# A change to a kernel

A Trainium2 kernel in raw Bass. Each change is traced through the code before it is run; then its result is given, and at the end why.

## The inputs

From the reference program:

~~~python
D_MODEL = 1024
BATCH = 1
SEQ = 1024
DEPTH = 2
DEC_BATCH = 8
DEC_SEQ = 16
PAST_LEN = 256
CHUNK = 64
META = 16
N_HEADS = 16
HEAD_DIM = 64
N_KV_A = 2
WINDOW = 128
WIN_CHUNKS = WINDOW // CHUNK
N_KV_B = 1
N_IDX_HEADS = 8
IDX_DIM = 64
TOPK_MAX = 256
Q_BLOCK = 128
D_FF = 2816
CONV_W = 3
NUM_BUCKETS = 32
MAX_DISTANCE = 128
EPS = 1e-6
N_A = (DEPTH + 1) // 2
N_B = DEPTH // 2
QKV_A = (N_HEADS + 2 * N_KV_A) * HEAD_DIM
QKV_B = (N_HEADS + 2 * N_KV_B) * HEAD_DIM
IN_B = QKV_B + N_IDX_HEADS * IDX_DIM + IDX_DIM + N_IDX_HEADS
SPLIT_B = (N_HEADS * HEAD_DIM, (N_HEADS + N_KV_B) * HEAD_DIM, QKV_B,
           QKV_B + N_IDX_HEADS * IDX_DIM, QKV_B + N_IDX_HEADS * IDX_DIM + IDX_DIM)
kernel_name = "hybrid_swa_sink_dsa_convffn_stream_step"
_drawn_inputs = setup_inputs
def setup_inputs(seed: int = 0) -> dict:
    key = jax.random.key(seed)
    ks = jax.random.split(key, 32)
    f32 = jnp.float32
    nbuf = min(WINDOW, PAST_LEN)
    def nrm(k, shape, scale=1.0):
        return jax.random.normal(k, shape, f32) * scale
    return {
        "x_prompt": nrm(ks[0], (BATCH, SEQ, D_MODEL)),
        "x_sample": nrm(ks[1], (DEC_BATCH, DEC_SEQ, D_MODEL)),
        "cache_meta_k_a": nrm(ks[2], (N_A, DEC_BATCH, META, N_KV_A, HEAD_DIM)),
        "cache_meta_v_a": nrm(ks[3], (N_A, DEC_BATCH, META, N_KV_A, HEAD_DIM)),
        "cache_win_k_a": nrm(ks[4], (N_A, DEC_BATCH, nbuf, N_KV_A, HEAD_DIM)),
        "cache_win_v_a": nrm(ks[5], (N_A, DEC_BATCH, nbuf, N_KV_A, HEAD_DIM)),
        "cache_meta_k_b": nrm(ks[6], (N_B, DEC_BATCH, META, N_KV_B, HEAD_DIM)),
        "cache_meta_v_b": nrm(ks[7], (N_B, DEC_BATCH, META, N_KV_B, HEAD_DIM)),
        "cache_k_b": nrm(ks[8], (N_B, DEC_BATCH, PAST_LEN, N_KV_B, HEAD_DIM)),
        "cache_v_b": nrm(ks[9], (N_B, DEC_BATCH, PAST_LEN, N_KV_B, HEAD_DIM)),
        "cache_kidx_b": nrm(ks[10], (N_B, DEC_BATCH, PAST_LEN, IDX_DIM)),
        "state_conv": nrm(ks[11], (DEPTH, DEC_BATCH, CONV_W - 1, D_FF)),
        "meta_tokens": nrm(ks[12], (META, D_MODEL)),
        "rpe_table": nrm(ks[13], (NUM_BUCKETS, N_HEADS), 0.5),
        "g_attn": 1.0 + nrm(ks[14], (DEPTH, D_MODEL), 0.01),
        "g_ffn": 1.0 + nrm(ks[15], (DEPTH, D_MODEL), 0.01),
        "g_final": 1.0 + nrm(ks[16], (D_MODEL,), 0.01),
        "w_qkv_a": nrm(ks[17], (N_A, D_MODEL, QKV_A), D_MODEL ** -0.5),
        "sinks_a": nrm(ks[18], (N_A, N_HEADS), 0.5),
        "w_o_a": nrm(ks[19], (N_A, N_HEADS * HEAD_DIM, D_MODEL), (N_HEADS * HEAD_DIM) ** -0.5),
        "w_in_b": nrm(ks[20], (N_B, D_MODEL, IN_B), D_MODEL ** -0.5),
        "w_o_b": nrm(ks[21], (N_B, N_HEADS * HEAD_DIM, D_MODEL), (N_HEADS * HEAD_DIM) ** -0.5),
        "w_gate": nrm(ks[22], (DEPTH, D_MODEL, D_FF), D_MODEL ** -0.5),
        "w_up": nrm(ks[23], (DEPTH, D_MODEL, D_FF), D_MODEL ** -0.5),
        "conv_w": nrm(ks[24], (DEPTH, CONV_W, D_FF), CONV_W ** -0.5),
        "conv_b": nrm(ks[25], (DEPTH, D_FF), 0.01),
        "w_down": nrm(ks[26], (DEPTH, D_FF, D_MODEL), D_FF ** -0.5),
    }
def setup_inputs(seed=0):
    import zlib
    import numpy as np
    out = dict(_drawn_inputs(seed))
    spreads = {}
    factors = {'g_attn': 2.943, 'g_ffn': 2.876, 'g_final': 5.714, 'sinks_a': 7.798, 'conv_b': 3.336}
    for name, (base, spread) in spreads.items():
        noise = np.random.default_rng([zlib.crc32(name.encode()), seed]).standard_normal(out[name].shape)
        drawn = base * np.exp(spread * noise) if base else spread * noise
        out[name] = __import__('jax').numpy.asarray(drawn.astype(out[name].dtype))
    for name, factor in factors.items():
        out[name] = (out[name] * factor).astype(out[name].dtype)
    return out
~~~

## The kernel

This version passes the check below. Parts that the changes do not touch are left out, as marked.

~~~python
from contextlib import ExitStack
import numpy as np
import concourse.bass as bass
from concourse import mybir
F32 = mybir.dt.float32
F32R = mybir.dt.float32r
I32 = mybir.dt.int32
I16 = mybir.dt.int16
U16 = mybir.dt.uint16
BF16 = mybir.dt.bfloat16
ALU = mybir.AluOpType
ACT = mybir.ActivationFunctionType
P = 128
D_MODEL = 1024
SEQ = 1024
META = 16
DEC_BATCH = 8
DEC_SEQ = 16
# ... lines 19 to 22 left out
HD = 64
# ... lines 24 to 32 left out
BIG = 1e30
KT = D_MODEL // P
FT = D_FF // P
SAMPLE = DEC_BATCH * DEC_SEQ
MAIN = META + SEQ
T = MAIN + SAMPLE + 2
NCH = 3
# ... lines 40 to 44 left out
BAND = 2 * P
FLEN = 384
SUB = DEC_BATCH * (2 + DEC_SEQ)
CW = META + BAND
# ... lines 49 to 79 left out
def build(nc, a, out):
    with ExitStack() as ctx:
        def sem(name):
            return ctx.enter_context(nc.semaphore(name))
# ... lines 84 to 104 left out
        ident = sb("ident", [P, P])
# ... lines 106 to 111 left out
        eps = sb("eps", [P, 1])
        cs = sb("conv_ctx", [P, FT, 18])
        sinkn = sb("sink_neg", [P, HEADS])
        small = sb("small", [P, 64])
# ... lines 116 to 124 left out
        R = rreg["rms_scale"]
# ... lines 126 to 145 left out
        x12 = region(
            2 * FULL,
            [("xh", [P, KT, T], F32R), ("xl", [P, KT, T], F32R)],
            [("x_in", [P, 9, D_MODEL], F32), ("m_in", [META, D_MODEL], F32)],
            [("ca", [P, HEADS // 2, 2 * CW], F32), ("vtok", [P, QT, P], F32), ("vmeta", [META, P], F32),
             ("ktok", [P, 3, P], F32), ("xa", [P, 3, 548], F32),
# ... lines 152 to 158 left out
        XH, XL = x12["xh"], x12["xl"]
        first = XL[:, :, META + 512:META + 512 + 288].bitcast(F32)
        x3 = region(
            FULL,
            [("q", [P, KT, T], F32)],
            [("crow", [20, 2, D_FF], F32), ("grow", [5, D_MODEL], F32), ("tab", [BUCKETS, HEADS], F32),
             ("bsel", [BUCKETS, FLEN], F32)],
            [("oh", [P, KT, T], F32R)],
            [("gu_hi", [P, 2, T], F32R), ("gu_lo", [P, 2, T], F32R), ("ctx_rows", [18, D_FF], F32)],
            [("rl2", [P, 1024], F32), ("rl3", [P, 1024], F32), ("kit_s", [P, DEC_BATCH, PAST], F32),
             ("ki_new", [P, 4, 2, P], F32), ("rl_s", [P, 4, 272], F32), ("skip_q", [P, 6 * T - 6208], F32),
# ... lines 170 to 173 left out
        x4 = region(
            4 * (3 * T + 1024) + 96,
            [("ga", [P, GA], F32), ("ac", [P, GA], F32), ("gb", [P, T], F32)],
            [("sq0", [P, T], F32), ("sq1", [P, T], F32), ("acc", [P, T], F32)],
            [("skip_t0", [P, T], F32), ("skip_t1", [P, T], F32), ("skip_t2", [P, T], F32), ("brow", [HEADS, FLEN], F32)],
            [("kt0", [P, T], F32), ("kt1", [P, T], F32), ("vf", [P, T], F32),
             ("kts_a", [P, 2, 160], F32), ("sbias_a", [P, 2, 160], F32), ("ri_a", [P, 2, 2, HD], F32)],
            [("skip_k", [P, 2 * T], F32), ("pta_v", [P, 2, 512], F32)],
            [("sbias_b", [P, 2, 288], F32), ("ptb_x", [P, 512], F32), ("skip_p1", [P, T - 1088], F32), ("skip_kt", [P, T], F32),
             ("xb2", [P, XBW], F32)],
            [("kit", [P, T], F32), ("kt2", [P, T], F32), ("ki_old", [P, 4, 2, P], F32),
             ("ki_spare", [P, T - 1024], F32), ("rl1", [P, 1024], F32)],
            [("skip_k0", [P, T], F32), ("kit2", [P, T], F32)],
# ... lines 187 to 193 left out
        with ExitStack() as st:
            ps = [psum(f"ps_gemm{i}", [P, NCH, 512], st) for i in range(2)]
        psum("ps_region", [P, 6 * 512])
        tb = [psum(f"ps_tr{i}", [P, 512]) for i in range(2)]
# ... lines 198 to 200 left out
        x_in = [sem(f"x_in{i}") for i in range(10)]
        dve_setup = sem("dve_setup")
        pe_tr = sem("pe_transposed")
        tr_out = [sem("tr_out_dve"), sem("tr_out_act")]
# ... lines 205 to 207 left out
        mm_done = sem("gemm_done")
        evac = [sem("gemm_out0"), sem("gemm_out1")]
        xh_done = sem("x_hi_done")
        xl_done = sem("x_lo_done")
# ... lines 212 to 217 stand in the diff
        ss_out = sem("square_mean_root_out")
        r_done = sem("rms_scale_done")
        rs_out = sem("final_roots_out")
# ... lines 221 to 233 left out
        for kind, c0, n in proj_a:
# ... lines 235 to 242 left out
        chunk_src = dict(enumerate(chunks))
        for i, (kind, c0, n) in enumerate(proj_b):
# ... lines 245 to 247 left out
        J_PA = 0
        J_WOA = J_PA + len(proj_a)
# ... lines 250 to 254 left out
        def last_job(c):
            def after_norm(base, i):
                return base + i
            if c < C_WOA:
                return after_norm(J_PA, c)
# ... lines 260 to 284 left out
        G_X = 21
# ... lines 286 to 555 left out
        def ffn_act(act, copy, l, j0):
            def tile(F, u, i, ju, jd):
# ... lines 558 to 563 left out
                copy(x3["gu_hi"][:, u, :], x4["gb"][:]).then_inc(guh_done, 1)
# ... lines 565 to 573 left out
        def ffn_dve(dve, l, j0):
# ... lines 575 to 609 left out
            def gate(F, u, j, i):
# ... lines 611 to 635 left out
            dve.memset(gb[:, T - 2:T], 0.0).then_inc(pad_ga, 1)
# ... lines 637 to 643 left out
            def take_ctx(gi0):
                for gi in (gi0, gi0 + 1):
# ... lines 646 to 648 left out
                    dve.tensor_copy(x3["ctx_rows"][:, 4 * gi * P:4 * gi * P + n], tb[g % 2][0:18, 0:n]).then_inc(tr_out[g % 2], 1)
# ... lines 650 to 723 left out
        def stream_bank(b):
            return po if b % 2 == 0 else tb[0]
# ... lines 726 to 734 left out
        def _(sp):
# ... lines 736 to 743 left out
            def load_ffn(l, c0):
                gate, up = a["w_gate"][l], a["w_up"][l]
# ... lines 746 to 748 left out
                for c, w, f in ((0, gate, 0), (1, up, 0), (2, gate, 1), (3, up, 1)):
                    one(c0 + c, w_cols(w, f * P, P), c0 + c - 1)
                with sp.Fori(0, FT // 2 - 1) as i:
                    f = 2 * i + 2
                    srcs = [gate[:, bass.ds(f * P, P)], None, None, up[:, bass.ds(f * P, P)],
                            gate[:, bass.ds(f * P + P, P)], up[:, bass.ds(f * P + P, P)]]
                    for k, src in enumerate(srcs):
# ... lines 756 to 763 left out
            def store_ctx(l, g0):
                sp.wait_ge(tr_out[0], (g0 + 7) // 2)
                sp.wait_ge(tr_out[1], (g0 + 6) // 2)
                rows = x3["ctx_rows"]
                sp.dma_start(out[11][l, 0], rows[0:2, :]).then_inc(ctx_out, 16)
                sp.dma_start(out[17][l].rearrange("b w f -> (b w) f"), rows[2:18, :]).then_inc(ctx_out, 16)
            sp.dma_start(ident[:], a["c_ident"]).then_inc(ident_in, 16)
# ... lines 771 to 780 stand in the diff
                sp.dma_start(x3["crow"][0:16, l, :], a["state_conv"][l].rearrange("b w f -> (b w) f")).then_inc(const_in, 16)
                sp.dma_start(x3["crow"][16:19, l, :], a["conv_w"][l]).then_inc(const_in, 16)
                sp.dma_start(x3["crow"][19:20, l, :], a["conv_b"][l:l + 1]).then_inc(const_in, 16)
# ... lines 784 to 799 left out
            sp.wait_ge(tr_out[1], 12)
            sp.dma_start(bias_dram.rearrange("h p f -> h p f"), x4["brow"][:].unsqueeze(1).to_broadcast([HEADS, P, FLEN])).then_inc(bias_out, 16)
            j = J_PA
# ... lines 803 to 827 left out
            sp.wait_ge(tr_out[0], (G_KV_A + 3) // 2 + (G_KV_A + 3) % 2)
            sp.wait_ge(tr_out[1], (G_KV_A + 4) // 2)
# ... lines 830 to 882 left out
            sp.wait_ge(mm_done, J_PB)
            sp.dma_start(x3["to_stream"][:], a["c_to_stream"]).then_inc(tos_in, 16)
            def load_ki(b):
# ... lines 886 to 892 stand in the diff
                load_w(c)
            sp.wait_ge(evac[J_PB % 2], J_PB // 2 + 1)
            sp.dma_start(x4["kit2"][64:128, :], x4["kit"][0:64, :]).then_inc(ki_dup, 16)
            for par in range(2):
                g = G_KI + par
                sp.wait_ge(tr_out[g % 2], g // 2 + 1)
# ... lines 899 to 923 left out
            for g in range(G_KV_B + 1, G_KV_B + 3):
                sp.wait_ge(tr_out[g % 2], g // 2 + 1)
            kvtok = hreg["kvtok"]
            for kv, (ip, im, isam) in enumerate(((6, 9, 14), (7, 10, 15))):
# ... lines 928 to 963 left out
            for c in range(C_WOB + 3, C_FFB):
                if c == C_WOB + 5:
                    sp.wait_ge(p_mul, 2 * NU)
                    for m in range(KT):
                        sp.dma_start(h[:, m, :], park_dram[:, m * T:(m + 1) * T]).then_inc(back[m], 16)
# ... lines 969 to 972 left out
            sp.dma_start(x12["gfin"][:], bass.AP(tensor=gf.tensor, offset=0, ap=[[0, P], [1, D_MODEL]])).then_inc(gf_in, 16)
            store_ctx(1, G_CTX_B)
            for tt in range(9):
                g = G_FIN + 9 + tt
                sp.wait_ge(tr_out[g % 2], g // 2 + 1)
                sp.wait_ge(fin_scaled, tt + 1)
                dst = out[0][0, P * tt:P * (tt + 1), :] if tt < 8 else out[1].rearrange("b t d -> (b t) d")
                sp.dma_start(dst, x12["yt"][:, tt, :]).then_inc(stores, 16)
# ... lines 981 to 983 left out
        def _(pool):
# ... lines 985 to 990 left out
                pool.tensor_tensor(wlo[c % 3][:, :, 0:n], raw[c % 2][:, :, 0:n],
                                   whi[c % 3][:, :, 0:n].bitcast(F32), ALU.subtract).then_inc(w_split, 1)
            def add_squares(m):
# ... lines 994 to 1002 stand in the diff
                    split(c)
                    if c in (c0 - 4, c0 - 2, c0):
                        add_one(m, c - c0 + 5)
# ... lines 1006 to 1021 left out
            def split_output(layer, i):
# ... lines 1023 to 1033 left out
                pool.tensor_tensor(dst(XL), o, dst(OH).bitcast(F32), ALU.subtract).then_inc(p_out, 1)
# ... lines 1035 to 1053 left out
            def add_stream_masks(i):
# ... lines 1055 to 1057 left out
                if b >= 0:
                    pool.wait_ge(mask_in, 16 * 8 * (b + 1))
                    pool.wait_ge(p_red, RED[1][STREAM_AT[b - 1]]["end"])
                    pool.tensor_tensor(rreg["comb_s"][:, :, 0:272], x4["sbias_b"][:, :, 0:272],
                                       hreg["mask_s"][:].unsqueeze(1).to_broadcast([P, 2, 272]), ALU.add).then_inc(p_comb, 1)
                else:
                    pool.tensor_copy(rreg["comb_s"][:, :, 256:272], x4["sbias_b"][:, :, 256:272]).then_inc(p_comb, 1)
            def add_masks(i):
# ... lines 1066 to 1077 left out
                if t == 0:
                    pool.tensor_copy(comb[:, BAND:BAND + 2 * META].rearrange("p (a n) -> p a n", a=2), two[:, :, P - META:P])
                    dst = comb[:, P:P + 320].rearrange("p (a n) -> p a n", a=2)[:, :, 0:P]
                    bias, mask = two[:, :, P:BAND], mask_b(0)[:, META:META + P]
                else:
                    dst = bass.AP(tensor=comb.tensor, offset=comb.offset, ap=[list(comb.ap[0]), [BAND + 2 * META, 2], [1, BAND]])
                    bias, mask = two, mask_b(t)[:, META + far_keys(t):META + far_keys(t) + BAND]
                pool.tensor_tensor(dst, bias, mask.unsqueeze(1).to_broadcast([P, 2, mask.shape[1]]), ALU.add).then_inc(p_comb, 1)
# ... lines 1086 to 1102 left out
            def scale_rows(i):
                j = J_PB + i
                pool.wait_ge(evac[j % 2], j // 2 + 1)
                dst = x4["kt2"][:] if i == 5 else q[:, i - 6, :]
# ... lines 1107 to 1113 stand in the diff
                pool.memset(m01[:], 0.0).then_inc(masks, 1)
                for c in range(6):
                    pool.memset(hreg["scm"][:, sc_off[c + 2]:sc_off[c + 2] + META], 0.0).then_inc(masks, 1)
# ... lines 1117 to 1121 left out
            for i, (kind, c0, n) in enumerate(proj_b):
# ... lines 1123 to 1125 left out
                if i == 4:
                    pool.wait_ge(tos_in, 16)
                    pool.wait_ge(wi_in, 16 * IDX_HEADS)
                    pool.tensor_tensor(x3["to_stream"][:], x3["to_stream"][:],
                                       x3["wi_rows"][:].unsqueeze(2).to_broadcast([P, DEC_BATCH, P]), ALU.mult).then_inc(tos_scaled, 1)
# ... lines 1131 to 1163 left out
        def _(pe):
            def tr_free(g):
                if g >= 2:
                    pe.wait_ge(tr_out[g % 2], g // 2)
            def gemm(c, j, x_hi, x_lo, n=P, gate=None, between=None, l=0, frees_low=False):
                pe.wait_ge(w_split, c + 1)
                if j >= 2:
                    pe.wait_ge(evac[j % 2], j // 2)
                wh, wl = whi[c % 3], wlo[c % 3]
                x0, ch = X0[l], CHL[l]
                if gate is not None:
                    for k in range(KT):
                        pe.wait_ge(xh_done, gate + k + 1)
                        for w in (wh, wl):
                            for m in range(NCH):
                                pe.matmul(ps[j % 2][0:n, m, 0:ch], w[:, k, 0:n], x_hi[:, k, x0 + m * ch:x0 + (m + 1) * ch],
                                          start=(k == 0 and w is wh), stop=False)
                    for k in range(KT):
                        pe.wait_ge(xl_done, low_count(gate // KT, k))
                        for m in range(NCH):
                            mm = pe.matmul(ps[j % 2][0:n, m, 0:ch], wh[:, k, 0:n], x_lo[:, k, x0 + m * ch:x0 + (m + 1) * ch],
                                           start=False, stop=(k == KT - 1))
                    mm.then_inc(mm_done, 1)
                    return
                for k in range(KT):
                    for w, x in ((wh, x_hi), (wh, x_lo), (wl, x_hi)):
                        for m in range(NCH):
                            mm = pe.matmul(ps[j % 2][0:n, m, 0:ch], w[:, k, 0:n], x[:, k, x0 + m * ch:x0 + (m + 1) * ch],
                                           start=(k == 0 and w is wh and x is x_hi), stop=(k == KT - 1 and w is wl))
                        if between is not None and x is x_lo:
                            between(k)
                        if frees_low and x is x_lo:
# ... lines 1196 to 1207 stand in the diff
                guh, gul = x3["gu_hi"], x3["gu_lo"]
                x0, ch = X0[m // 2], CHL[m // 2]
                gemm(c0, j0, XH, XL, gate=8 * m, l=m // 2)
                square_sum(m, G_END_A if m == 1 else G_END_B)
                for k in range(1, 4):
                    gemm(c0 + k, j0 + k, XH, XL, l=m // 2)
                def job(c, j, i, n_it):
# ... lines 1215 to 1219 left out
                    for k in range(KT):
                        for w, x in ((wh, XH), (wh, XL), (wl, XH)):
                            for m_ in range(NCH):
                                mm = pe.matmul(ps[j % 2][:, m_, 0:ch], w[:, k, :], x[:, k, x0 + m_ * ch:x0 + (m_ + 1) * ch],
                                               start=(k == 0 and w is wh and x is XH), stop=(k == KT - 1 and w is wl))
                    mm.then_inc(mm_done, 1)
                def down(c, j, i, f_done):
# ... lines 1227 to 1230 left out
                    for m_ in range(KT):
                        pe.wait_ge(evac[(j + m_) % 2], (j + m_) // 2 + 6 * i)
                        pe.nop(nofuse=True)
                        for u in range(2):
                            wh, wl = whi[(c + u) % 3], wlo[(c + u) % 3]
                            for w, x in ((wh, guh), (wh, gul), (wl, guh)):
                                for i_ in range(NCH):
# ... lines 1238 to 1291 left out
            def prompt(layer, lead, scores, keys, values, meta_values):
# ... lines 1293 to 1313 left out
                def products(g):
# ... lines 1315 to 1323 left out
                    bank, slot = out_bank(layer, i), pt_slot(layer, g["v"])
# ... lines 1325 to 1345 left out
                    if not layer and u["b"] is not None and u["b"] >= 0:
# ... lines 1347 to 1349 left out
                        for h in range(KV_A):
                            c = slice(HD * h, HD * (h + 1))
                            pe.matmul(bank[HD * r:HD * (r + 1), c], x12["sa_v"][:, s2, c], slot[:, HD * h:HD * (h + 1)],
                                      start=True, stop=False)
                            mm = pe.matmul(bank[HD * r:HD * (r + 1), c], x12["sa_vc"][:, s2, c],
# ... lines 1355 to 1375 left out
            for k in range(KT):
                mm = pe.transpose(tb[0][:, k * 5:(k + 1) * 5], x3["grow"][:, k * P:(k + 1) * P], ident[0:5, 0:5])
            mm.then_inc(pe_tr, 1)
            for g in range(1, G_X):
                tt, kk = divmod(g - 1, 2)
                if kk == 0:
                    pe.wait_ge(x_in[tt], 16)
                tr_free(g)
                for i in range(4):
                    k = 4 * kk + i
                    if tt < 9:
                        mm = pe.transpose(tb[g % 2][:, i * P:(i + 1) * P], x12["x_in"][:, tt, k * P:(k + 1) * P], ident[:])
                    else:
                        mm = pe.transpose(tb[g % 2][:, i * META:(i + 1) * META], x12["m_in"][:, k * P:(k + 1) * P], ident[0:META, 0:META])
                mm.then_inc(pe_tr, 1)
            def constants():
                pe.wait_ge(const_in, 16 * N_CONST)
                for l in range(2):
                    g = G_X + l
                    tr_free(g)
                    for f in range(FT):
                        mm = pe.transpose(tb[g % 2][:, f * 20:(f + 1) * 20], x3["crow"][:, l, f * P:(f + 1) * P], ident[0:20, 0:20])
                    mm.then_inc(pe_tr, 1)
# ... lines 1399 to 1412 stand in the diff
            pe.wait_ge(evac[j % 2], j // 2 + 1)
            for gi in range(2):
                g = G_KV_A + gi
                tr_free(g)
                for i in range(4):
                    mm = pe.transpose(tb[g % 2][:, i * P:(i + 1) * P], x4["vf"][:, cols(4 * gi + i)], ident[:])
# ... lines 1419 to 1421 left out
            pe.transpose(tb[g % 2][:, 0:P], x4["vf"][:, 0:P], ident[:])
            pe.transpose(tb[g % 2][:, P:2 * P], x4["vf"][:, MAIN:MAIN + SAMPLE], ident[:]).then_inc(pe_tr, 1)
            g = G_KV_A + 3
            tr_free(g)
            for i, c in enumerate((cols(QT - 1), slice(MAIN, MAIN + SAMPLE), slice(0, P))):
                for kv in range(KV_A):
                    mm = pe.transpose(tb[g % 2][:, i * P + kv * HD:i * P + (kv + 1) * HD], kt_a(kv)[64:128, c], ident[64:128, 64:128])
            mm.then_inc(pe_tr, 1)
            def keys_a(g):
# ... lines 1431 to 1434 left out
                for kv in range(KV_A):
                    d = slice(HD * kv, HD * (kv + 1))
                    for src, rows, c in ((x12["sa_k"], P, 0), (x12["sa_kc"], 32, P)):
                        for p in range(2):
                            mm = pe.matmul(tb[j % 2][HD * p:HD * (p + 1), 160 * kv + c:160 * kv + c + rows],
                                           src[0:rows, b % 2, d], ident[0:rows, 0:rows], start=True, stop=True)
# ... lines 1441 to 1474 left out
            pe.wait_ge(tr_out[0], (G_END_A + 1) // 2)
            pe.wait_ge(tr_out[1], G_END_A // 2)
# ... lines 1477 to 1483 left out
            for m_ in range(KT):
                gemm(C_WOA + m_, J_WOA + m_, OH, XL, frees_low=m_ == KT - 1)
            ffn(C_FFA, J_FFA, 1, 0, G_CTX_A)
# ... lines 1487 to 1493 stand in the diff
                tr_free(g)
                for i, tt in enumerate((range(0, 5), range(5, 9))[par]):
                    c = cols(tt) if tt < 8 else slice(MAIN, MAIN + SAMPLE)
                    mm = pe.transpose(tb[g % 2][:, 72 * i:72 * (i + 1)], x4["kit"][0:72, c], ident[0:72, 0:72])
                mm.then_inc(pe_tr, 1)
            def cached(b):
# ... lines 1500 to 1502 left out
                for i in range(2):
                    mm = pe.transpose(tb[g % 2][:, P * i:P * (i + 1)], ki_cached(b)[:, i, :], ident[:])
                mm.then_inc(pe_tr, 1)
            gemm(C_PB + 2, J_PB + 2, XH, XL, between=cached)
# ... lines 1507 to 1515 left out
            def mixed(j):
                m0, m1 = ((0, MIX), (MIX, MIXED))[j - J_MIX]
                def some(k):
                    if k == 0:
                        pe.wait_ge(evac[(j - 1) % 2], (j - 1) // 2 + 1)
                        if j == J_MIX:
                            pe.wait_ge(ki_dup, 16)
                            for g in (G_KIS + DEC_BATCH - 2, G_KIS + DEC_BATCH - 1):
                                pe.wait_ge(tr_out[g % 2], g // 2 + 1)
                    for m in range(m0 + k * (m1 - m0) // KT, m0 + (k + 1) * (m1 - m0) // KT):
                        index_chunk(m)
                gemm(C_PB + j - J_PB, j, XH, XL, between=some)
# ... lines 1528 to 1534 left out
            def stream_products(b):
                if b >= 2:
                    pe.wait_ge(ix_srelu, b - 1)
                bank = stream_bank(b)
# ... lines 1539 to 1564 left out
            for gi in range(3):
# ... lines 1566 to 1569 left out
                if gi:
                    pe.wait_ge(tr_out[(g - 1) % 2], (g - 1) // 2 + 1)
                for i in range(4 if gi < 2 else 2):
                    tt = 4 * gi + i
# ... lines 1574 to 1648 left out
            pe.wait_ge(tr_out[0], (G_END_B + 1) // 2)
            pe.wait_ge(tr_out[1], G_END_B // 2)
# ... lines 1651 to 1659 left out
            for m_ in range(KT):
                gemm(C_WOB + m_, J_WOB + m_, OH, XL, l=1, frees_low=m_ == KT - 1)
# ... lines 1662 to 1664 left out
            def turn_final(gi):
                g = G_FIN + gi
                kk, tt = divmod(gi, 9)
                c = cols(tt) if tt < 8 else slice(MAIN, MAIN + SAMPLE)
                tr_free(g)
                for i in range(4):
                    mm = pe.transpose(tb[g % 2][:, P * i:P * (i + 1)], h[:, 4 * kk + i, c], ident[:])
# ... lines 1672 to 1679 stand in the diff
                mm = pe.matmul(far[0][:, tt:tt + 1], x4["sq0"][:, c], mean_w[:, 0:1], start=False, stop=True)
            mm.then_inc(mm_done, 1)
            for gi in range(3, 18):
                turn_final(gi)
        def take_rows(eng, copy, g):
            eng.wait_ge(pe_tr, g + 1)
            bank = tb[g % 2]
            if g == 0:
                src, dst = bank[:, 0:40].rearrange("p (k n) -> p k n", k=KT), gT[:]
            elif g < G_X:
                tt, kk = divmod(g - 1, 2)
                if tt < 9:
                    c = cols(tt) if tt < 8 else slice(MAIN, MAIN + SAMPLE)
                    src, dst = bank[:, :].rearrange("p (k n) -> p k n", k=4), h[:, 4 * kk:4 * kk + 4, c]
                else:
                    src = bank[:, 0:4 * META].rearrange("p (k n) -> p k n", k=4)
                    dst = h[:, 4 * kk:4 * kk + 4, 0:META]
            elif g < G_X + 2:
                src, dst = bank[:, 0:20 * FT].rearrange("p (f n) -> p f n", f=FT), convT[:, g - G_X]
            else:
                src, dst = bank[0:HEADS, 0:FLEN], x4["brow"][:]
            copy(dst, src).then_inc(tr_out[g % 2], 1)
        def take_pair_probs(eng, copy, layer, g):
            j, bank, w = g["j"], tb[g["j"] % 2], g["w"]
            eng.wait_ge(p_tr, j + 1)
            if g["keys"] is not None:
# ... lines 1706 to 1709 left out
                copy(dst, bank[:, 0:w]).then_inc(p_ev[j % 2], 1)
# ... lines 1711 to 1717 left out
            copy(pt_slot(layer, v)[:, 0:w], bank[:, 0:w]).then_inc(p_ev[j % 2], 1)
        def take_kv_a(eng, copy, g):
            eng.wait_ge(pe_tr, g + 1)
            i = g - G_KV_A
            bank = tb[g % 2]
            if i < 2:
                ins = copy(x12["vtok"][:, 4 * i:4 * i + 4, :], bank[:, :].rearrange("p (k n) -> p k n", k=4))
            elif i == 2:
                copy(x12["vmeta"][:], bank[0:META, 0:P])
                ins = copy(rreg["vsam"][:], bank[:, P:2 * P])
            else:
                copy(x12["ktok"][:, 0:2, :], bank[:, 0:2 * P].rearrange("p (k n) -> p k n", k=2))
                ins = copy(x12["ktok"][0:META, 2, :], bank[0:META, 2 * P:3 * P])
            ins.then_inc(tr_out[g % 2], 1)
        @block.scalar
        def _(act):
            def copy(dst, src, scale=1.0):
                return act.activation(dst, src, ACT.Copy, scale=scale)
            def norm(m, j_prev):
                if m == 1:
# ... lines 1738 to 1758 stand in the diff
                    for g in gs:
                        if g["who"] == "act":
                            take_pair_probs(act, copy, layer, g)
                def probs(i, r):
# ... lines 1763 to 1767 left out
                    act.activation(x, x, ACT.Exp, bias=stat(0, i, r), scale=-1.0, accum_out=stat(1, i, r)).then_inc(p_exp, 1)
                def repeat_inverse(i):
# ... lines 1770 to 1772 left out
                    copy(inverse(layer, i), stat(2, i).unsqueeze(2).to_broadcast([P, 2, HD])).then_inc(p_wide, 1)
                for n in range(NU + LAG):
# ... lines 1775 to 1778 left out
                    part(parts[1])
                    if WIDE < n <= NU:
                        repeat_inverse(n - 1)
# ... lines 1782 to 1793 stand in the diff
            for g in range(G_KV_A, G_END_A):
                if g % 2:
                    take_kv_a(act, copy, g)
            prompt(0)
            norm(1, J_FFA)
            ffn_act(act, copy, 0, J_FFA)
            norm(2, J_PB)
            act.wait_ge(parked, 16)
            def take_cached(b):
                g = G_KIS + b
                act.wait_ge(pe_tr, g + 1)
                copy(x3["kit_s"][:, b, :], tb[g % 2][:, 0:PAST]).then_inc(tr_out[g % 2], 1)
# ... lines 1806 to 1824 left out
            def counts(view, cand_at, n_before):
                act.wait_ge(cand_new, cand_at)
                for k, c in enumerate(ACT_COLS):
# ... lines 1828 to 1831 left out
                    act.activation(out_, x, ACT.Sign, bias=candm[:, c:c + 1], scale=-1.0,
                                   accum_out=cnt[:, c:c + 1]).then_inc(act_cnt, 1)
            def take_projection(i):
                j = J_PB + i
                act.wait_ge(mm_done, j + 1)
                if i == 5:
                    copy(c3(x4["kt2"][:]), pse(j)).then_inc(evac[j % 2], 1)
                else:
                    copy(c3(q[:, i - 6, :]), pse(j), -HD ** -0.5).then_inc(evac[j % 2], 1)
            def take_kv_b(g):
# ... lines 1842 to 1844 left out
                copy(hreg["kvtok"][:, k:k + m, :], tb[1][:, 0:P * m].rearrange("p (k n) -> p k n", k=m)).then_inc(tr_out[g % 2], 1)
# ... lines 1846 to 1850 left out
            for n, (kind, j, view) in enumerate(steps):
# ... lines 1852 to 1856 left out
            prompt(1)
            norm(3, J_FFB)
            ffn_act(act, copy, 1, J_FFB)
# ... lines 1860 to 1866 stand in the diff
                y = x12["yt"][:, tt, 0:512]
                copy(y, y, rs_f[:, tt:tt + 1]).then_inc(fin_scaled, 1)
        @block.vector
        def _(dve):
            def copy(dst, src):
                return dve.tensor_copy(dst, src)
            def low_part(m, k):
                dve.wait_ge(xh_done, 8 * m + k + 1)
                g = gT[:, k, NORM_G[m]:NORM_G[m] + 1]
# ... lines 1876 to 1892 stand in the diff
                        if m == 3:
                            dve.wait_ge(back[k], 16)
                        residual(dve, (m - 1) // 2, j0 + k, k)
                    if k:
                        if m == 2:
                            low_part(m, k - 1)
                        if k < KT - 1 or m not in (1, 3):
                            add_square(m, k - 1)
# ... lines 1901 to 1904 left out
                if m in (1, 3):
                    add_square(m, KT - 2)
                    dve.wait_ge(xl_read, KT * (m // 2 + 1))
                    low_part(m, KT - 1)
                    add_square(m, KT - 1)
                if m < 4:
                    scale(m)
            def prompt(layer, reduce_far, reduce_near, between):
# ... lines 1913 to 1921 left out
                def part(gs):
                    for g in gs:
                        if g["who"] == "dve":
                            take_pair_probs(dve, copy, layer, g)
                        if finished(layer, g) is not None:
                            finish(finished(layer, g))
                for n in range(NU + LAG):
# ... lines 1929 to 1937 left out
                    if 1 <= n <= NU:
# ... lines 1939 to 1941 left out
                        dve.reciprocal(stat(2, n - 1), stat(1, n - 1)).then_inc(p_rinv, 1)
# ... lines 1943 to 1948 left out
                    between(n)
                for v in range(V_END[layer] - 2, V_END[layer]):
                    if BY_V[v]["last"]:
                        finish(BY_V[v]["u"])
# ... lines 1953 to 1965 stand in the diff
            for i, (kind, c0, _) in enumerate(proj_a):
                j = J_PA + i
                dve.wait_ge(mm_done, j + 1)
                src = pse(j)
                if kind == "k":
                    dve.tensor_tensor(c3(x4["kt0"][0:64, :]), src[0:64], c3(R[0:64, :]), ALU.mult)
                    ins = dve.tensor_tensor(c3(x4["kt1"][64:128, :]), src[64:128], c3(R[64:128, :]), ALU.mult)
                elif kind == "v":
                    ins = dve.tensor_tensor(c3(x4["vf"][:]), src, c3(R[:]), ALU.mult)
                else:
                    ins = dve.scalar_tensor_tensor(c3(q[:, c0 // P, :]), src, -HD ** -0.5, c3(R[:]), ALU.mult, ALU.mult)
                ins.then_inc(evac[j % 2], 1)
# ... lines 1978 to 1981 left out
            for g in range(G_KV_A, G_END_A):
                if g % 2 == 0:
                    take_kv_a(dve, copy, g)
# ... lines 1985 to 1987 left out
            dve.memset(OH[:, :, T - 2:T].bitcast(F32), 0.0).then_inc(pad_done, 1)
# ... lines 1989 to 2002 left out
            def reduce_a(i, r):
# ... lines 2004 to 2008 left out
                if u["b"] is not None:
                    bias = x4["sbias_a"][:, r, :] if u["b"] >= 0 else x4["sbias_a"][:, r, 128:144]
                    sink = srow[:, r, 2:3]
                else:
                    bias = ca[:, u["pr"], CW * r:CW * (r + 1)] if u["t"] else first[:, u["pr"], 144 * r:144 * (r + 1)]
                    sink = sinkn[:, 2 * u["pr"] + r:2 * u["pr"] + r + 1]
                dve.tensor_tensor_reduce(x_of(0, i)[:, a:b], far[r][:, o:o + w], bias, 1.0, sink, ALU.add, ALU.min,
                                         stat(0, i, r)).then_inc(p_red, 1)
            prompt(0, lambda i, r: None, reduce_a, mask_window)
# ... lines 2018 to 2024 stand in the diff
            dve.wait_ge(ctx_out, 32)
            def take_qi(i):
                j = J_PB + 1 + i
# ... lines 2028 to 2031 left out
                o = MAIN - 2 * CH
                dve.tensor_tensor(x3["qis"][:, :, i, :], src[:, 2, o:o + SAMPLE].rearrange("p (b t) -> p b t", b=DEC_BATCH),
                                  R[:, MAIN:MAIN + SAMPLE].rearrange("p (b t) -> p b t", b=DEC_BATCH), ALU.mult)
                dve.tensor_tensor(c3(dst[:]), pse(j), c3(R[:]), ALU.mult).then_inc(evac[j % 2], 1)
            take_qi(0)
            kitok = hreg["kitok"]
            for par in range(2):
# ... lines 2039 to 2041 left out
                src = tb[g % 2][:, 0:72 * n].rearrange("p (k c) -> p k c", k=n)
                dve.tensor_copy(kitok[:, 5 * par:5 * par + n, 0:HD], src[:, :, 0:HD])
                dve.tensor_scalar(kitok[:, 5 * par:5 * par + n, HD:], src[:, :, HD:], wi_scale, None, ALU.mult).then_inc(tr_out[g % 2], 1)
# ... lines 2045 to 2057 left out
            for g in (G_KI, G_KI + 1):
                dve.wait_ge(tr_out[g % 2], g // 2 + 1)
            for i, (n0, n1) in enumerate(((0, half // 2), (half // 2, 3 * half // 2))):
# ... lines 2061 to 2069 left out
            def F(o, n=7):
                return small[:, o:o + n]
# ... lines 2072 to 2075 left out
            def done(ins):
                ins.then_inc(srch, 1)
# ... lines 2078 to 2085 left out
            def counts(view, n_before, i=None, per=0):
                for k, c in enumerate(DVE_COLS):
# ... lines 2088 to 2090 left out
                    dve.tensor_scalar(unread[k % 2][:, 0:x.shape[1]], x, candm[:, c:c + 1], None, ALU.is_lt, ALU.add,
                                      accum_out=cnt[:, c:c + 1]).then_inc(cnt_done, 1)
                wait_at(dve, act_cnt, 3 * n_before + 3, 3 * per, i)
                wait_at(dve, cnt_done, 4 * n_before + 4, 4 * per, i)
            for c in range(6):
                ins = dve.memset(inadm[c], -BIG)
# ... lines 2097 to 2109 left out
            def flip(fill):
                for c in range(7):
                    x = search_cols(c)
                    ins = dve.tensor_scalar(x, x, sign[:, c:c + 1], None, ALU.mult)
                done(ins)
                for c in range(6):
                    ins = dve.memset(inadm[c], fill)
                done(ins)
            def bits(view, kind, top, rounds, unroll):
                for k in range(unroll + 1):
                    ins = dve.memset(bv[:, k:k + 1], 2.0 ** (top - k))
# ... lines 2121 to 2140 left out
            for c in range(7):
                ins = dve.scalar_tensor_tensor(low_kept(c), high_half(c), high[:, c:c + 1], low_half(c), ALU.is_equal, ALU.mult)
# ... lines 2143 to 2157 left out
            def mask_step(c, k, made):
# ... lines 2159 to 2167 left out
                elif k == 2:
                    dve.tensor_scalar(B, x, t1, None, ALU.is_gt, ALU.add, accum_out=cnt[:, c:c + 1]).then_inc(srch, 1)
# ... lines 2170 to 2181 left out
            def reduce_far_b(i, r):
                t = UNITS[i]["t"]
                F = far_keys(t)
# ... lines 2185 to 2193 left out
            def reduce_near_b(i, r):
# ... lines 2195 to 2199 left out
                if t is None:
                    bias = rreg["comb_s"][:, r, 0:w] if w > META else rreg["comb_s"][:, r, 256:272]
                    dve.tensor_tensor_reduce(x[:, w * r:w * (r + 1)], far[r][:, o:o + w], bias, 1.0, BIG, ALU.add, ALU.min,
# ... lines 2203 to 2220 left out
            def mask_between(n):
                if n == 2:
                    dve.memset(OH[:, :, T - 2:T].bitcast(F32), 0.0).then_inc(pad_done, 1)
# ... lines 2224 to 2230 left out
            for gi in range(18):
                g = G_FIN + gi
                kk, tt = divmod(gi, 9)
# ... lines 2234 to 2240 stand in the diff
                    dve.tensor_tensor(y, tb[g % 2][:], gain, ALU.mult).then_inc(tr_out[g % 2], 1)
                else:
                    dve.scalar_tensor_tensor(y, tb[g % 2][:], rs_f[:, tt:tt + 1], gain, ALU.mult, ALU.mult).then_inc(tr_out[g % 2], 1)
OUT_SHAPES = [
    (1, SEQ, D_MODEL), (DEC_BATCH, DEC_SEQ, D_MODEL),
# ... lines 2246 to 2252 left out
def kernel(**inputs):
# ... lines 2254 to 2263 left out
    out = [nc.dram_tensor(f"out_{i}", shape, F32, kind="ExternalOutput").ap() for i, shape in enumerate(OUT_SHAPES)]
# ... lines 2265 to 2267 left out
~~~

## The check

Each version is built for the chip and then run in the instruction-level simulator with its race detector on. The run must end, and the outputs must be finite and agree with the reference within bounds. A version can fail by a data race, a semaphore race, a deadlock, NaN or inf, wrong values, a read of memory that it has not written, or a refusal by the build. The simulator fills memory that was never written with NaN and refuses most reads of bytes that still belong to an earlier tile. The race detector takes semaphore waits and drains, with what follows from them, as order. Queue order serves between TensorE's matmuls and transposes, except in the row-tile case below; on another engine it does not order a compute instruction's write after an earlier compute instruction's read, whatever the distance. It also counts as data races, when nothing orders them, two engines on one PSUM bank and 32-partition quadrant, reads included; two matmuls from different row tiles of one tiling mode into one bank and quadrant; and two Pool instructions in which different Q7 cores both read or both write the same 16 partitions, the cores being counted from each operand's start partition. A wait on an engine's compute instruction covers its earlier compute instructions. Most reads of SBUF or PSUM bytes last written under another tensor's name are refused, padding included.

## Change 1, to the kernel above

~~~diff
--- before.py
+++ after.py
@@ -212,6 +212,13 @@
         xl_read = sem("o_lo_read_by_last_job")
         def low_count(m, k):
             return KT * m + k + 1
+        x_squared = sem("x_squares_summed")
+        x_root = sem("x_roots_done")
+        x_inv = sem("x_inverse_roots_done")
+        x_spread = sem("x_inverse_roots_spread")
+        x_scale = sem("x_scale_out")
+        x_r = small[:, 44:54]
+        X_TILES = ((0, 1, 2, 3), (4, 5, 6, 7), (8, 9))
         sq_done = sem("square_done")
         acc_done = sem("squares_added")
         ss_done = sem("square_mean_done")
@@ -771,10 +778,10 @@
             sp.dma_start(x3["grow"][0:2], a["g_attn"]).then_inc(gains_in, 16)
             sp.dma_start(x3["grow"][2:4], a["g_ffn"]).then_inc(gains_in, 16)
             sp.dma_start(x3["grow"][4:5], a["g_final"].rearrange("(a d) -> a d", a=1)).then_inc(gains_in, 16)
+            sp.dma_start(x12["m_in"][:], a["meta_tokens"]).then_inc(x_in[9], 16)
             for tt in range(QT):
                 sp.dma_start(x12["x_in"][:, tt, :], a["x_prompt"][0, P * tt:P * (tt + 1), :]).then_inc(x_in[tt], 16)
             sp.dma_start(x12["x_in"][:, 8, :], a["x_sample"].rearrange("b t d -> (b t) d")).then_inc(x_in[8], 16)
-            sp.dma_start(x12["m_in"][:], a["meta_tokens"]).then_inc(x_in[9], 16)
             for c in range(2):
                 load_w(c)
             for l in range(2):
@@ -886,7 +893,7 @@
                 src = a["cache_kidx_b"][0, b].rearrange("(a p) d -> p a d", p=P)
                 for p in range(2):
                     sp.dma_start(ki_cached(b)[:, :, HD * p:HD * (p + 1)], src).then_inc(ki_in[b], 16)
-            sp.wait_ge(ss_done, 9)
+            sp.wait_ge(ss_done, 6)
             for b in range(DEC_BATCH):
                 load_ki(b)
             for c in range(C_PB + 3, C_PB + 5):
@@ -994,9 +1001,9 @@
                 for k in range(1, KT, 2):
                     add_one(m, k)
             def add_one(m, k):
-                pool.wait_ge(sq_done, 8 * m + k + 1)
+                pool.wait_ge(sq_done, 8 * (m - 1) + k + 1)
                 if k > 1:
-                    pool.wait_ge(acc_done, 7 * m + k - 1)
+                    pool.wait_ge(acc_done, 7 * (m - 1) + k - 1)
                 pool.tensor_tensor(x4["acc"][:], x4["acc"][:], x4["sq0"][:], ALU.add).then_inc(acc_done, 1)
             def split_ffn(c0, m):
                 for c in range(c0 - 5, c0 + 4):
@@ -1107,7 +1114,7 @@
                 pool.tensor_tensor(dst, dst, R[:], ALU.mult).then_inc(p_scaled, 1)
             def set_masks_b():
                 pool.wait_ge(parked, 16)
-                pool.wait_ge(sq_done, 24)
+                pool.wait_ge(sq_done, 16)
                 pool.wait_ge(xl_done, low_count(2, KT - 1))
                 pool.wait_ge(ix_sum, DEC_BATCH)
                 m01 = hreg["m01"]
@@ -1196,12 +1203,12 @@
                             mm.then_inc(xl_read, 1)
                 mm.then_inc(mm_done, 1)
             def square_sum(m, g):
-                pe.wait_ge(acc_done, 7 * (m + 1))
+                pe.wait_ge(acc_done, 7 * m)
                 pe.wait_ge(tr_out[0], (g + 1) // 2)
                 pe.wait_ge(tr_out[1], g // 2)
                 for i in range(NCH):
                     if i == 2:
-                        pe.wait_ge(ss_out, 3 * m + 1)
+                        pe.wait_ge(ss_out, 3 * m - 2)
                     pe.matmul(tb[i % 2][:, 0:CH], mean_w[:], x4["acc"][:, i * CH:(i + 1) * CH],
                               start=True, stop=True).then_inc(ss_done, 1)
             def ffn(c0, j0, m, gu0, g_ctx):
@@ -1399,14 +1406,25 @@
                 g = G_X + 2
                 tr_free(g)
                 pe.matmul(tb[g % 2][0:HEADS, 0:FLEN], x3["tab"][:], x3["bsel"][:], start=True, stop=True).then_inc(pe_tr, 1)
-            def squares_between(k):
-                if k == 6:
-                    square_sum(0, G_X)
+            def spread_x_scale():
+                pe.wait_ge(x_inv, 1)
+                pe.wait_ge(tr_out[0], (G_X + 1) // 2)
+                pe.wait_ge(tr_out[1], G_X // 2)
+                for n, tiles in enumerate(X_TILES):
+                    if n == 2:
+                        pe.wait_ge(x_scale, 1)
+                    for i, tt in enumerate(tiles):
+                        w = META if tt == 9 else P
+                        mm = pe.matmul(tb[n % 2][:, P * i:P * i + w], x_r[0:w, tt:tt + 1].to_broadcast([w, P]), ident[0:w, 0:w],
+                                       start=True, stop=True)
+                    mm.then_inc(x_spread, 1)
             pe.wait_ge(dve_setup, 1)
             for i, (kind, _, n) in enumerate(proj_a):
-                gemm(i, J_PA + i, XH, XL, n, gate=0 if i == 0 else None, between=squares_between if i == 1 else None)
+                gemm(i, J_PA + i, XH, XL, n, gate=0 if i == 0 else None)
+                if i == 0:
+                    spread_x_scale()
                 if i == 1:
-                    pe.wait_ge(ss_out, 3)
+                    pe.wait_ge(x_scale, 3)
                     constants()
             pe.wait_ge(kdup, 32)
             j = J_PA + 1
@@ -1487,7 +1505,7 @@
             gemm(C_PB, J_PB, XH, XL, HD + IDX_HEADS, gate=16)
             square_sum(2, G_KI)
             gemm(C_PB + 1, J_PB + 1, XH, XL)
-            pe.wait_ge(ss_out, 9)
+            pe.wait_ge(ss_out, 6)
             pe.wait_ge(evac[J_PB % 2], J_PB // 2 + 1)
             for par in range(2):
                 g = G_KI + par
@@ -1672,8 +1690,8 @@
                 mm.then_inc(pe_tr, 1)
             for gi in range(3):
                 turn_final(gi)
-            pe.wait_ge(acc_done, 7 * 4 + 6)
-            pe.wait_ge(sq_done, 8 * 5)
+            pe.wait_ge(acc_done, 7 * 3 + 6)
+            pe.wait_ge(sq_done, 8 * 4)
             for tt in range(9):
                 c = cols(tt) if tt < 8 else slice(MAIN, MAIN + SAMPLE)
                 pe.matmul(far[0][:, tt:tt + 1], x4["acc"][:, c], mean_w[:, 0:1], start=True, stop=False)
@@ -1738,21 +1756,20 @@
                     act.wait_ge(stores, 16 * 22)
                 def high_part(k):
                     copy(XH[:, k, :], h[:, k, :], gT[:, k, NORM_G[m]:NORM_G[m] + 1]).then_inc(xh_done, 1)
-                if m == 0:
-                    for k in range(KT):
-                        high_part(k)
                 for k in range(KT):
                     if m:
                         j = j_prev - KT + k
                         act.wait_ge(evac[j % 2], j // 2 + 1)
-                    if 0 < m < 4:
+                    if m < 4:
                         high_part(k)
+                    if m == 0:
+                        continue
                     dst = x4["acc"] if k == 0 else x4["sq0"] if k % 2 else x4["sq1"]
                     if k >= 3:
-                        act.wait_ge(acc_done, 7 * m + k - 2)
+                        act.wait_ge(acc_done, 7 * (m - 1) + k - 2)
                     act.activation(dst[:], h[:, k, :], ACT.Square).then_inc(sq_done, 1)
-                for i in range(NCH if m < 4 else 0):
-                    act.wait_ge(ss_done, 3 * m + i + 1)
+                for i in range(NCH if 0 < m < 4 else 0):
+                    act.wait_ge(ss_done, 3 * (m - 1) + i + 1)
                     act.activation(R[:, i * CH:(i + 1) * CH], tb[i % 2][:, 0:CH], ACT.Sqrt, bias=eps[:, 0:1]).then_inc(ss_out, 1)
             def prompt(layer):
                 def part(gs):
@@ -1782,12 +1799,34 @@
                     if n < NU:
                         probs(n, 1)
                     part(parts[2])
-            for g in range(1, G_X, 2):
-                take_rows(act, copy, g)
+            act.wait_ge(dve_setup, 4)
+            act.activation(small[:, 54:55], eps[:, 0:1], ACT.Sqrt, bias=eps[:, 0:1])
+            for n, tt in enumerate((9, 0, 1, 2, 3, 4, 5, 6, 7, 8)):
+                w = META if tt == 9 else P
+                x = x12["m_in"][:] if tt == 9 else x12["x_in"][:, tt, :]
+                act.wait_ge(x_in[tt], 16)
+                if n >= 2:
+                    act.wait_ge(x_squared, n - 1)
+                act.activation(x4["sq1" if n % 2 else "sq0"][0:w, 0:D_MODEL], x, ACT.Square,
+                               accum_out=x_r[0:w, tt:tt + 1]).then_inc(x_squared, 1)
+                if tt == 8:
+                    take_rows(act, copy, 18)
+            act.wait_ge(x_squared, 10)
+            act.activation(x_r, x_r, ACT.Sqrt, bias=eps[:, 0:1], scale=1.0 / D_MODEL).then_inc(x_root, 1)
             act.wait_ge(tr_out[0], (G_X + 1) // 2)
             act.wait_ge(tr_out[1], G_X // 2)
             act.wait_ge(dve_setup, 3)
             norm(0, 0)
+            for n, tiles in enumerate(X_TILES):
+                act.wait_ge(x_spread, n + 1)
+                bank = tb[n % 2]
+                if n < 2:
+                    c0 = META + 4 * P * n
+                    ins = copy(R[:, c0:c0 + 4 * P], bank[:])
+                else:
+                    copy(R[:, MAIN:MAIN + SAMPLE], bank[:, 0:P])
+                    ins = copy(R[:, 0:META], bank[:, P:P + META])
+                ins.then_inc(x_scale, 1)
             for g in range(G_X, G_LOAD):
                 take_rows(act, copy, g)
             act.wait_ge(mm_done, J_WOA)
@@ -1860,7 +1899,7 @@
             norm(4, J_FIN)
             act.wait_ge(mm_done, J_FIN + 1)
             act.activation(rs_f[:], far[0][:, 0:9], ACT.Sqrt, bias=eps[:, 0:1]).then_inc(rs_out, 1)
-            act.wait_ge(r_done, 13)
+            act.wait_ge(r_done, 10)
             for tt in range(9):
                 g = G_FIN + tt
                 act.wait_ge(tr_out[g % 2], g // 2 + 1)
@@ -1876,17 +1915,17 @@
                 dve.scalar_tensor_tensor(XL[:, k, :], h[:, k, :], g, XH[:, k, :].bitcast(F32),
                                          ALU.mult, ALU.subtract).then_inc(xl_done, 1)
             def add_square(m, k):
-                if k and (k % 2 == 0 or m == 0 or (m in (1, 3) and k == KT - 1)):
-                    dve.wait_ge(sq_done, 8 * m + k + 1)
+                if k and (k % 2 == 0 or (m in (1, 3) and k == KT - 1)):
+                    dve.wait_ge(sq_done, 8 * (m - 1) + k + 1)
                     if k > 1:
-                        dve.wait_ge(acc_done, 7 * m + k - 1)
+                        dve.wait_ge(acc_done, 7 * (m - 1) + k - 1)
                     dve.tensor_tensor(x4["acc"][:], x4["acc"][:], x4["sq1" if k % 2 == 0 else "sq0"][:], ALU.add).then_inc(acc_done, 1)
             def scale(m):
                 for i in range(NCH):
-                    dve.wait_ge(ss_out, 3 * m + i + 1)
+                    dve.wait_ge(ss_out, 3 * (m - 1) + i + 1)
                     r = R[:, i * CH:(i + 1) * CH]
                     dve.reciprocal(r, r).then_inc(r_done, 1)
-                dve.wait_ge(r_done, 3 * (m + 1))
+                dve.wait_ge(r_done, 3 * m)
             def add_and_norm(m, j0):
                 for k in range(KT + 1):
                     if k < KT:
@@ -1953,13 +1992,18 @@
             dve.memset(mean_w[:], 1.0 / D_MODEL).then_inc(dve_setup, 1)
             dve.memset(h[:, :, T - 2:T], 0.0).then_inc(dve_setup, 1)
             dve.memset(eps[:], EPS).then_inc(dve_setup, 1)
-            for g in range(0, G_X, 2):
-                take_rows(dve, copy, g)
+            dve.memset(x_r, 1.0).then_inc(dve_setup, 1)
+            dve.memset(R[:, T - 2:T], 1.0).then_inc(dve_setup, 1)
+            for g in range(G_X):
+                if g != 18:
+                    take_rows(dve, copy, g)
             for k in range(KT):
                 low_part(0, k)
-            for k in range(KT):
-                add_square(0, k)
-            scale(0)
+                if k == 1:
+                    dve.wait_ge(x_root, 1)
+                    dve.reciprocal(x_r, x_r).then_inc(x_inv, 1)
+            dve.wait_ge(dve_setup, 5)
+            dve.wait_ge(x_scale, 3)
             dve.wait_ge(const_in, 16 * N_CONST)
             dve.tensor_tensor(sinkn[:], row15, sinkn[:], ALU.subtract).then_inc(s_srow, 1)
             dve.tensor_tensor(srow[:, :, 2], srow[:, :, 1], srow[:, :, 0], ALU.subtract).then_inc(s_srow, 1)
@@ -2018,7 +2062,7 @@
             add_and_norm(1, J_WOA)
             ffn_dve(dve, 0, J_FFA)
             add_and_norm(2, J_PB - KT)
-            dve.wait_ge(sq_done, 24)
+            dve.wait_ge(sq_done, 16)
             dve.wait_ge(mm_done, J_PB + 1)
             dve.tensor_tensor(c3(x4["kit"][0:72, :]), pse(J_PB)[0:72], c3(R[0:72, :]), ALU.mult).then_inc(evac[J_PB % 2], 1)
             dve.wait_ge(parked, 16)
@@ -2234,7 +2278,7 @@
                 if gi == 3:
                     dve.wait_ge(rs_out, 1)
                     dve.reciprocal(rs_f[:], rs_f[:]).then_inc(r_done, 1)
-                    dve.wait_ge(r_done, 13)
+                    dve.wait_ge(r_done, 10)
                 dve.wait_ge(pe_tr, g + 1)
                 y, gain = x12["yt"][:, tt, 512 * kk:512 * (kk + 1)], x12["gfin"][:, 512 * kk:512 * (kk + 1)]
                 if kk == 0:
~~~

### Trace

1. Hunks in order.
- New semaphores x_squared, x_root, x_inv, x_spread and x_scale; x_r = small[:, 44:54]; X_TILES.
- The m_in DMA is issued before x_in.
- SP: ss_done 9→6. Pool: sq_done and acc_done bases 8m→8(m-1) and 7m→7(m-1); set_masks_b 24→16.
- PE: square_sum bases lowered; squares_between replaced by spread_x_scale (tb[0], tb[1]); later waits 9→6, 34→27, 40→32.
- ACT: norm(0) makes only high parts. Row squares go to sq0/sq1 with sums in x_r, then a root, then copies of tb into R. Of the g below 21, ACT takes only g=18.
- DVE: two memsets added (x_r, the R pad); takes every g below 21 but 18; reciprocal of x_r after low_part(0,1); waits x_scale 3; counts lowered.

2. Shapes. T = 16+1024+128+2 = 1170, so MAIN = 1040 and the pad is 1168:1170. R copies: n=0 covers 16:528, n=1 covers 528:1040, n=2 covers 1040:1168 and 0:16. The last two columns come from `dve.memset(R[:, T - 2:T], 1.0)`, closed for DVE's own reads by `dve.wait_ge(dve_setup, 5)`. All 1170 columns are written under R's name.

3. Squares. ACT waits dve_setup 4, so h's pad, eps and x_r are set; x_r is fourth of five increments from one engine. n=0 is tt=9: rows 0:16 of m_in into sq0, sum in x_r[0:16, 9]. n=1 is tt=0 into sq1. n=2 reuses sq0 after x_squared >= 1. n=9 (tt=8) goes to sq1 after x_squared >= 8, which covers n=7. Each is 1024 of 1170 columns. Every write-after-write is ordered.

4. Root. `act.wait_ge(x_squared, 10)` precedes an in-place Sqrt over 128 rows and 10 columns. Are rows 16:128 of column 9 written? The memset gave them 1.0, so nothing is NaN. Value: sqrt(sum/1024 + eps), then DVE's reciprocal after x_root: the wanted root-mean-square scale. The table warm-up reads eps and writes column 54, outside x_r.

5. Can XH overwrite x_in too soon? ACT writes XH after x_squared 10 and after tr_out 11 and 10, so its own reads and PE's transposes are over. DVE writes XL, which overlaps m_in, only after xh_done, which follows the same waits.

6. Mixed incrementers on tr_out[0]. PE before g=18 waits tr_out[0] >= 9: g=0..16, all DVE. ACT's take of g=18 waits pe_tr 19 and brings 10. PE before g=20 waits 10; DVE takes g=20 with pe_tr 21 and brings 11. The increments at this handover are chained, so no wait can be met by another one. For tr_out[1], g=1..19 are ten, all DVE. ACT's write of h[:, 4:8, MAIN:MAIN+128] reaches DVE through xh_done, and DVE's own h writes reach its low parts the same way, since ACT waited on tr_out before high_part. Bank conflict: ACT reads tb[0] for g=18 while DVE reads tb[1] for g=17 or 19. Different banks.

7. Deadlock trial. ACT's squares need DMAs and dve_setup only. g=18 needs PE, which needs DVE's takes up to 17; DVE stands before nothing of ACT's until g=20. The x_root increment precedes norm(0). DVE does low parts 0 and 1, meets x_root, does x_inv, then low parts 2..7. PE's gated job 0 needs 8 high and 8 low parts, then x_inv 1. ACT waits x_spread after norm(0); PE gives it after job 0. At n=2 PE waits x_scale 1, which ACT gives after n=0. DVE then waits x_scale 3. PE's job 1 has no evac wait (j < 2). No cycle.

8. Spread product. lhsT is x_r[0:w, tt:tt+1] broadcast to [w,128] with step 0, rhs is ident[0:w,0:w]; out[m,c] = x_r[c]. Both are fp32 in SBUF and the output is at most 128 columns. Bank n=0 gets 512 columns, exactly one. Each start=True clears bits and not data, as the Trainium skill's PSUM page states, and nothing accumulates across tiles. At n=2 a 128-row and a 16-row matmul share tb[0]; they are not two row tiles of one mode. A step-0 weight column lies inside the fast-load range, which fp32 does not use anyway.

9. Bank reuse. PE waits tr_out 11 and 10 before tb. n=2 rewrites tb[0] after x_scale 1. constants() writes g=21 in tb[1] after `pe.wait_ge(x_scale, 3)`. ACT's second n=2 copy carries the increment and covers the first. Closed.

10. x4 overlay. DVE's writes of kt0, kt1 and vf overlay sq0 and sq1. DVE has met x_root, behind all ten squares. brow starts at 3T, past them. acc is no longer written at m=0; norm(1) writes it whole at k=0 before any add.

11. Counts. Norms 1..4 give sq_done 8 each: after norm 2, 16; at the end 32. acc_done is 7 per norm: 21+6 = 27. ss_out and ss_done: 3 and 6 after norms 1 and 2. square_sum(1): `3 * m - 2` = 1, the first Sqrt. scale(1) waits ss_out 1..3 and r_done 3; scale(3) reaches 9, and the final reciprocal makes 10. add_one at m=1, k=5: sq_done 6, acc_done 4, the old event shifted by one norm. The dropped `m == 0` arm of add_square has no caller left. m=2 keeps odd k for Pool, even k for DVE.

12. Removed waits. Was scale(0)'s r_done ordering R for DVE? x_scale 3 replaces it. squares_between's acc_done wait guarded an acc that no one now uses. norm(0)'s ss_done waits become x_spread.

13. Limits of the print. Other users of small[:, 44:55], early users of R's bytes, and unseen waits on the shifted semaphores stand in lines left out. Nothing printed contradicts the new values.

14. Weighing. No fault follows. The riskiest new access is DVE and ACT sharing tr_out[0] and h around g=18, closed by `tr_free(g)` before g=18 and g=20 and by the tr_out waits before norm(0). The forecast is a pass.

Verdict before the run: it passes the check (chance of passing: 82 in 100).

### Result

The version passed the check. It also gave the right result on a Trainium2 chip.

## Why change 1 passed

A near version failed with a data race:

~~~text
RaceCondition: Single-core race (core 0)
READ(rms_scale) without proper synchronization with prior op WRITE(rms_scale) which is DVE instruction #34, but this READ is only synchronized with DVE instructions through #33.
Prior Instruction I-16082 : DVE Memset out=[dt.float32@rms_scale_set+1168:[[1170, 128], [1, 2]]] mode=Const constant=1065353216 
Current Instruction I-16088 : DVE TensorTensor wait:S[gemm_done]>=1 out=[dt.float32@kt0_set:[[1170, 64], [1, 1170]]] in=[dt.float32@ps_gemm0_set:[[1536, 64], [512, 3], [1, 390]], dt.float32@rms_scale_set:[[1170, 64], [1, 1170]]] op=AluOpType.mult 
~~~

From that version to this one:

~~~diff
--- before.py
+++ after.py
@@ -1994,4 +1994,5 @@
             dve.memset(eps[:], EPS).then_inc(dve_setup, 1)
             dve.memset(x_r, 1.0).then_inc(dve_setup, 1)
+            dve.memset(R[:, T - 2:T], 1.0).then_inc(dve_setup, 1)
             for g in range(G_X):
                 if g != 18:
@@ -2002,5 +2003,5 @@
                     dve.wait_ge(x_root, 1)
                     dve.reciprocal(x_r, x_r).then_inc(x_inv, 1)
-            dve.memset(R[:, T - 2:T], 1.0)
+            dve.wait_ge(dve_setup, 5)
             dve.wait_ge(x_scale, 3)
             dve.wait_ge(const_in, 16 * N_CONST)
~~~

The likeliest break is the two pad columns of `R`. Before the change ACT's three Sqrt pieces covered all 1170 columns, DVE took reciprocals in place, and `dve.wait_ge(r_done, 3 * (m + 1))` ordered them before use. Now ACT's copies from `tb` fill only 0:1168, and DVE's own `dve.memset(R[:, T - 2:T], 1.0)` fills 1168:1170.

The near version issued that memset after the low parts, with no increment. Its message names exactly this pair: the Memset at offset 1168 (DVE #34) and the TensorTensor into `kt0`, which reads all 1170 columns but "is only synchronized with DVE instructions through #33". The wait on `gemm_done` and `dve.wait_ge(x_scale, 3)` follow PE and ACT work and do not cover it.

The passing version moves the memset to the setup, adds `.then_inc(dve_setup, 1)` as the fifth increment, and waits `dve.wait_ge(dve_setup, 5)` before the first use of `R`.

The deciding rule is that DVE queue order does not make a DVE write visible to a later DVE read. The message shows it, and the Trainium skill's VectorE page says the DRAIN does not make a same-engine read-after-write safe. That page also says one intervening DVE op removed the stale read; the near version has the `sinkn` and `srow` ops between, so harm on a chip is uncertain, and no chip run of the near version is shown.

The trace in hindsight. Step 2 decided it: it found columns 1168:1170 outside ACT's copies and closed them with `dve.wait_ge(dve_setup, 5)`, the wait that the near version lacked. Step 14 names another place as riskiest, the shared `tr_out[0]`; its waits do close that one.

Two details are false. Step 7 says that g=18 needs DVE's takes up to 17. `tr_free(18)` waits `tr_out[0]` >= 9, which needs the takes up to g=16; the take of g=17 is needed only before g=19. The absence of a cycle stands. Step 10 says "kt0, kt1 and vf overlay sq0 and sq1". Each is T wide from the start of `x4`, so `kt0` and `kt1` overlay `sq0` and `sq1`, while `vf` overlays `acc`. The conclusion stands, since `acc` is unused at m=0.

The counts recheck: 11 and 10 takes, 16, 27, 32, and `r_done` 10. Step 13 rested on left-out lines; the pass settles its doubts for the simulated run, and the chip gave the right result.

To carry over. When a buffer's producer moves to another engine and leaves a few columns to a memset on the consumer's own Vector queue, check that something orders the memset before the consumer's first full-width read: an explicit drain, or a wait, direct or through another engine, for a count that the memset or a later compute instruction of that queue increments.
